# A change to a kernel

A Trainium2 kernel in raw Bass. Each change is traced through the code before it is run; then its result is given, and at the end why.

## The inputs

From the reference program:

~~~python
D_MODEL = 1024
BATCH = 1
SEQ = 256
DEPTH = 2
N_MIXERS = 2
EPS = 1e-6
GLA_HEADS = 4
GLA_DK = D_MODEL // 2 // GLA_HEADS
GLA_DV = D_MODEL // GLA_HEADS
GLA_GATE_RANK = 16
GLA_GATE_NORM = 16.0
GLA_CHUNK = 64
GLA_IN = 2 * GLA_HEADS * GLA_DK + 2 * GLA_HEADS * GLA_DV + GLA_GATE_RANK
MOBA_HEADS = 8
MOBA_HD = D_MODEL // MOBA_HEADS
MOBA_BLOCK = 256
MOBA_TOPK = 3
MOBA_QCHUNK = 64
MOBA_IN = 3 * MOBA_HEADS * MOBA_HD
ROPE_THETA = 10000.0
D_FF = 4 * D_MODEL
N_GLA_LAYERS = (DEPTH + 1) // 2
N_MOBA_LAYERS = DEPTH // 2
kernel_name = "hybrid_gla_moba_adaln_trunk"
_drawn_inputs = setup_inputs
def setup_inputs(seed: int = 0) -> dict:
    key = jax.random.key(seed)
    ks = jax.random.split(key, 20)
    D = D_MODEL
    nrm = lambda k, shape, fan_in: jax.random.normal(k, shape, jnp.float32) * (fan_in ** -0.5)
    x = jax.random.normal(ks[0], (BATCH, SEQ, D), jnp.float32)
    c = jax.random.normal(ks[1], (BATCH, D), jnp.float32)
    positions = jnp.broadcast_to(jnp.arange(SEQ, dtype=jnp.int32), (BATCH, SEQ))
    return {
        "x": x,
        "c": c,
        "positions": positions,
        "ada_w": nrm(ks[2], (DEPTH, D, 6 * D), D),
        "ada_b": 0.01 * jax.random.normal(ks[3], (DEPTH, 6 * D), jnp.float32),
        "norm_mix_g": 1.0 + 0.05 * jax.random.normal(ks[4], (DEPTH, D), jnp.float32),
        "norm_mlp_g": 1.0 + 0.05 * jax.random.normal(ks[5], (DEPTH, D), jnp.float32),
        "gla_w_in": nrm(ks[6], (N_GLA_LAYERS, D, GLA_IN), D),
        "gla_w_gate_up": nrm(ks[7], (N_GLA_LAYERS, GLA_GATE_RANK, GLA_HEADS * GLA_DK), GLA_GATE_RANK),
        "gla_b_gate": 0.01 * jax.random.normal(ks[8], (N_GLA_LAYERS, GLA_HEADS * GLA_DK), jnp.float32),
        "gla_onorm_g": 1.0 + 0.05 * jax.random.normal(ks[9], (N_GLA_LAYERS, GLA_DV), jnp.float32),
        "gla_w_out": nrm(ks[10], (N_GLA_LAYERS, GLA_HEADS * GLA_DV, D), GLA_HEADS * GLA_DV),
        "moba_w_in": nrm(ks[11], (N_MOBA_LAYERS, D, MOBA_IN), D),
        "moba_q_norm_g": 1.0 + 0.05 * jax.random.normal(ks[12], (N_MOBA_LAYERS, MOBA_HD), jnp.float32),
        "moba_k_norm_g": 1.0 + 0.05 * jax.random.normal(ks[13], (N_MOBA_LAYERS, MOBA_HD), jnp.float32),
        "moba_w_out": nrm(ks[14], (N_MOBA_LAYERS, MOBA_HEADS * MOBA_HD, D), MOBA_HEADS * MOBA_HD),
        "mlp_w1": nrm(ks[15], (DEPTH, D, D_FF), D),
        "mlp_w2": nrm(ks[16], (DEPTH, D_FF, D), D_FF),
    }
def setup_inputs(seed=0):
    import zlib
    import numpy as np
    out = dict(_drawn_inputs(seed))
    spreads = {}
    factors = {'gla_b_gate': 8.0, 'moba_q_norm_g': 8.0, 'moba_k_norm_g': 8.0}
    for name, (base, spread) in spreads.items():
        noise = np.random.default_rng([zlib.crc32(name.encode()), seed]).standard_normal(out[name].shape)
        drawn = base * np.exp(spread * noise) if base else spread * noise
        out[name] = __import__('jax').numpy.asarray(drawn.astype(out[name].dtype))
    for name, factor in factors.items():
        out[name] = (out[name] * factor).astype(out[name].dtype)
    return out
~~~

## The kernel

This version passes the check below. Parts that the changes do not touch are left out, as marked.

~~~python
from contextlib import ExitStack
import concourse.bass as bass
from concourse import mybir
F32 = mybir.dt.float32
F32R = mybir.dt.float32r
I32 = mybir.dt.int32
ALU = mybir.AluOpType
ACT = mybir.ActivationFunctionType
X_AXIS = mybir.AxisListType.X
P = 128
TB = 2
COLS = 512
# ... lines 13 to 21 left out
def trunk_kernel(nc, x_d, c_d, pos_d, ada_w, ada_b, mix_g, mlp_g, gla_in, gla_up, gla_bg, gla_og,
                 gla_out, moba_in, moba_qg, moba_kg, moba_out, w1_d, w2_d, eye_d, keep_d, amask_d,
                 restart_d, invf_d, out_d):
    DEPTH, D = mix_g.shape
    KC = D // P
    SEQ = x_d.shape[1]
    RANK, HDK = gla_up.shape[1:]
    DV = gla_og.shape[1]
    GH = gla_out.shape[1] // DV
    DK = HDK // GH
# ... lines 32 to 36 left out
    assert (SEQ, D, DK, HD, DV) == (TB * P, 1024, P, P, 256) and D == 2 * COLS and 2 * GH == MH
# ... lines 38 to 46 left out
    with ctx:
        def sb(name, shape, dt=F32):
            return ctx.enter_context(nc.sbuf_tensor(name, shape, dt))
        def sem(name):
            return ctx.enter_context(nc.semaphore(name))
        w_raw = sb("w_raw", [P, RAW, 2, UNIT])
        w_hi = sb("w_hi", [P, SPLIT, UNIT], F32R)
        w_lo = sb("w_lo", [P, SPLIT, UNIT], F32R)
        ada_raw = sb("ada_raw", [P, 2, KC // 2, COLS])
        ada_acc = sb("ada_acc", [P, ADA_ACC, COLS])
        x = sb("x", [P, TB, D])
        a_hi = sb("a_hi", [P, KC, SEQ], F32R)
        a_lo = sb("a_lo", [P, KC, SEQ], F32R)
        m_hi = sb("m_hi", [P, HC, SEQ], F32R)
        m_lo = sb("m_lo", [P, HC, SEQ], F32R)
        gates = sb("gates", [P, 2, D])
        eye = sb("eye", [P, P])
        keep = sb("keep", [P, P], I32)
        ones = sb("ones", [P, P])
        rows = sb("rows", [P, P])
        cols = sb("cols", [P, P])
        sel = sb("sel", [P, 1])
        c_act = sb("c_act", [P, KC])
        modc = sb("modc", [P, DEPTH, 4, KC])
        stat = sb("stat", [P, 192])
# ... lines 72 to 80 stand in the diff
        ARENA = 14 * K1 + 512
        arena = sb("arena", [P, ARENA])
        def area(at, *shape):
# ... lines 84 to 86 left out
            assert at + n <= ARENA
            v = arena[:, at:at + n]
# ... lines 89 to 94 left out
        hT = area(2 * K1, KC, SEQ)
# ... lines 96 to 102 left out
        g_z = area(6 * K1, GH, SEQ)
        k_tailT = area(6 * K1, GH, SEQ)
        g_t = area(7 * K1, GH, SEQ)
        g_e = area(8 * K1, GH, SEQ)
        att = area(8 * K1, TB, GH, P)
        g_i = area(9 * K1, GH, SEQ)
        k_inv = area(10 * K1, GH, SEQ)
        q_dec = area(11 * K1, GH, SEQ)
        k_tail = area(12 * K1, TB, GH, DK)
        g_s = area(3 * K1, GH, SEQ)
        state = [None, area(7 * K1, GH, DV), area(9 * K1, GH, DV), area(6 * K1, GH, DV)]
        restart = area(12 * K1, GH * NCH, L)
# ... lines 115 to 126 left out
        c_rows = area(2 * K1, P)[0:KC]
        ada_pre = [area((4 + 2 * i) * K1, KC // 2, COLS) for i in range(4)]
        ada_row = [area(13 * K1, 2, COLS)[0:97], area(10 * K1, 2, COLS)[0:97]]
        ps = ctx.enter_context(nc.psum_tensor("ps", [P, 8, COLS], F32))
# ... lines 131 to 136 left out
        vec_in, glr_in, out_sem = sem("vec_in"), sem("glr_in"), sem("out_sem")
        x_in = [sem(f"x_in{i}") for i in range(TB)]
        tab_in, con_in = sem("tab_in"), sem("con_in")
        gb_in = [sem(f"gb_in{i}") for i in range(DEPTH)]
# ... lines 141 to 147 stand in the diff
        row_ok = sem("row_ok")
        col_T = sem("col_T")
        c_in, c_T, c_ok = sem("c_in"), sem("c_T"), sem("c_ok")
# ... lines 151 to 164 left out
        z_p, kT_p, qT_p, kt_p, att_p, u_p, o_p, glr_p = (sem("z_p"), sem("kT_p"), sem("qT_p"), sem("kt_p"),
                                                         sem("att_p"), sem("u_p"), sem("o_p"), sem("glr_p"))
        glr_ok, z_ok, ez_ok, G_ok, eG_ok, kd_ok, qd_ok = (sem("glr_ok"), sem("z_ok"), sem("ez_ok"), sem("G_ok"),
# ... lines 168 to 174 stand in the diff
        s_p, mx_ok, ex_ok, pn_ok, pT_p, pT_ok = (sem("s_p"), sem("mx_ok"), sem("ex_ok"), sem("pn_ok"),
                                                 sem("pT_p"), sem("pT_ok"))
        C_MIX, C_MLP = 0, DEPTH * KC
        C_BG = C_MLP + DEPTH * KC
        C_AB = C_BG + GH
        N_ROWS = C_AB + DEPTH * 4 * KC
# ... lines 181 to 185 left out
        N_PAIRS = [0, 4, 12, 20]
        A_NORM, A_OUT = [0, 8, 16, 28], [4, 24]
        def tile(tb):
            return slice(tb * P, (tb + 1) * P)
# ... lines 190 to 205 left out
        def _(pool):
            def vec(at, n, src):
                nc.gpsimd.dma_start(rows[at:at + n, :], src).then_inc(vec_in, 16)
            vec(C_MIX, DEPTH * KC, mix_g.rearrange("l (k p) -> (l k) p", p=P))
            vec(C_MLP, DEPTH * KC, mlp_g.rearrange("l (k p) -> (l k) p", p=P))
            vec(C_BG, GH, gla_bg[0, :].rearrange("(k p) -> k p", p=P))
            for l in range(DEPTH):
# ... lines 213 to 224 stand in the diff
            nc.gpsimd.dma_start(restart.rearrange("p a b -> p (a b)"), restart_d.to_broadcast([P, GH * SEQ])
                                ).then_inc(con_in, 16)
            nc.gpsimd.dma_start(keep[:, :], keep_d).then_inc(con_in, 16)
            nc.gpsimd.dma_start(onorm[:, :], gla_og.to_broadcast([P, DV])).then_inc(con_in, 16)
            nc.gpsimd.dma_start(amask[:, :], amask_d).then_inc(con_in, 16)
# ... lines 230 to 235 stand in the diff
                                    ).then_inc(ada_sw_in[half], 16)
            for l, first, end in ((0, 5, 12), (1, 0, 7)):
# ... lines 238 to 241 left out
            with pool.Fori(7, 11) as n:
                for half in range(2):
                    pool.wait_ge(ada_pe, 2 * n - 2 * 7 + 8 + half + 1)
# ... lines 245 to 249 left out
        def _(sp):
            def load_ada(b, half):
                if b == 3:
                    sp.wait_ge(ada_pe, half + 1)
# ... lines 254 to 328 left out
        def _(pe):
            mm, tr = nc.tensor.matmul, nc.tensor.transpose
# ... lines 331 to 334 left out
            def project(u0, banks, a_wait=None, side={}):
                for u in range(4):
                    pe.wait_ge(lo_made, u0 + u + 1)
                    if a_wait is not None:
# ... lines 339 to 347 left out
            def project_tiles(u0, banks, a_wait=None, side={}, y_done=False):
                for tb in range(TB):
                    for u in range(4):
                        if tb == 0:
                            pe.wait_ge(lo_made, u0 + u + 1)
                        if a_wait is not None:
# ... lines 354 to 371 left out
            def ada_rows(b, half, bank):
# ... lines 373 to 384 left out
                z.then_inc(ada_pe, 1)
            def ada_cols(i, bank, c0=0):
                pe.wait_ge(row_ok, i + 1)
                for q in range(4):
                    z = mm(ps[:, bank, c0 + q:c0 + q + 1], ada_row[i // 4][:, i % 2, q * P:(q + 1) * P],
                           sel[0:97, :], start=True, stop=True)
                z.then_inc(col_T, 1)
            def fin_gate(b, bank):
                pe.wait_ge(ada_mac, 8 * (ada_turn(b) + 1))
                mm(ps[:, bank, :], ones[:, :], ada_acc[:, acc_slot(b)], start=True, stop=True).then_inc(gate_p, 1)
            def turn_norm(v, tb):
# ... lines 396 to 398 left out
                for k in range(KC):
                    bank, at = chunk_at(v, k)
# ... lines 401 to 403 left out
            def first_norm():
# ... lines 405 to 407 left out
                pe.wait_ge(set_up, 3)
# ... lines 409 to 417 left out
            def turn_o(pair):
                pe.wait_ge(in_out, 10 + 2 * pair)
                pe.wait_ge(ot_ok, pair + 1)
# ... lines 421 to 436 left out
            def mlp(l):
# ... lines 438 to 461 left out
                def down(u0, j, first):
                    for u in range(4):
# ... lines 464 to 466 left out
                        for tb in range(TB):
                            for h in range(2):
                                z = three(ps[:, y_bank(1, h, tb), :], m_hi[:, u, tile(tb)], m_lo[:, u, tile(tb)],
                                          u, slice(h * COLS, (h + 1) * COLS), first and u == 0, False)
# ... lines 471 to 485 left out
                for tb in range(TB if l + 1 < DEPTH else 1):
                    for u in range(4):
# ... lines 488 to 491 left out
                        for h in range(2):
                            z = three(ps[:, y_bank(1, h, tb), :], m_hi[:, u, tile(tb)], m_lo[:, u, tile(tb)],
                                      u, slice(h * COLS, (h + 1) * COLS), False, u == 3)
# ... lines 495 to 504 left out
                for h in range(2 if l + 1 == DEPTH else 0):
                    for u in range(4):
                        z = three(ps[:, y_bank(1, h, 1), :], m_hi[:, u, tile(1)], m_lo[:, u, tile(1)],
                                  u, slice(h * COLS, (h + 1) * COLS), False, u == 3)
                        if h == 1:
                            z.then_inc(unit_used, 1)
                    if h == 0:
# ... lines 512 to 520 stand in the diff
                    for h in range(GH):
                        z = mm(ps[:, h // 2, (h % 2) * SEQ:(h % 2 + 1) * SEQ], glr_up[:, h * DK:(h + 1) * DK],
                               glrT[:, :], start=True, stop=True)
                    z.then_inc(z_p, 1)
                def turn_tok(which, bank, done):
                    for h in range(GH):
# ... lines 527 to 529 left out
                    z.then_inc(done, 1)
                def turn_k():
                    pe.wait_ge(in_out, 2)
# ... lines 533 to 539 stand in the diff
                    for tb in range(TB):
                        for h in range(GH):
                            z = tr(ps[:, 2 + tb, h * DK:(h + 1) * DK], k_tailT[:, h, tile(tb)], eye[:, :])
                    z.then_inc(kt_p, 1)
                def scores():
                    pe.wait_ge(qd_ok, 1)
                    for tb in range(TB):
                        for h in range(GH):
                            z = mm(ps[:, tb, h * P:(h + 1) * P], k_inv[:, h, tile(tb)], q_dec[:, h, tile(tb)],
                                   start=True, stop=True)
                    z.then_inc(att_p, 1)
                def update(h):
# ... lines 552 to 558 left out
                    for c in range(NCH - 1):
                        q = slice(64 * (c % 2), 64 * (c % 2) + 64)
                        z = mm(ps[:, 2 * (h % 2) + c % 2, (c // 2) * DV:(c // 2 + 1) * DV],
                               k_tail[q, c // 2, h, :], g_v[q, c // 2, h * DV:(h + 1) * DV], start=True, stop=True)
                    z.then_inc(u_p, 1)
                def output(pair):
                    pe.wait_ge(st_ok, 3 + pair)
                    for tb in range(TB):
                        for h in (2 * pair, 2 * pair + 1):
                            o = ps[:, 2 * pair + tb, (h % 2) * DV:(h % 2 + 1) * DV]
                            z = mm(o, att[:, tb, h, :], g_v[:, tb, h * DV:(h + 1) * DV], start=True, stop=True)
                            for c in (2 * tb, 2 * tb + 1):
                                if c == 0:
                                    continue
                                q = slice(64 * (c % 2), 64 * (c % 2) + 64)
                                z = mm(o[q], q_dec[:, h, c * L:(c + 1) * L], state[c][:, h, :],
                                       start=False, stop=True, skip_group_check=True)
                    z.then_inc(o_p, 1)
# ... lines 577 to 585 stand in the diff
                        if n == 0:
                            pe.wait_ge(a_ok, u + 1)
                        if (n, u) == (0, 2):
                            pe.wait_ge(mod_red, 4)
                        for k in range(2):
                            for tb in range(TB):
# ... lines 592 to 608 stand in the diff
                turn_o(0)
                pe.wait_ge(on_ok, 2)
                for i in range(2):
                    fin_gate(4 + i, 2 + i)
            def moba():
# ... lines 614 to 617 left out
                def rows(i, half):
                    if i == 0:
                        pe.wait_ge(set_up, 4)
                    elif half == 0:
                        ada_cols(3 + i, 1, 4 * (i - 1))
# ... lines 623 to 634 left out
                def scores(h):
# ... lines 636 to 640 left out
                    mm(ps[:, h % 2, 0:P], b_qT[:, h, 0:P], b_kT[:, h, 0:P], start=True, stop=True)
                    mm(ps[:, h % 2, P:3 * P], b_qT[:, h, P:2 * P], b_kT[:, h, :], start=True, stop=True
# ... lines 643 to 650 left out
                def values(h):
                    pe.wait_ge(pT_ok, h + 1)
                    o = ps[:, 4 + h // 2, (h % 2) * SEQ:(h % 2 + 1) * SEQ]
                    mm(o, b_v[:, 0, h * HD:(h + 1) * HD], b_pT[:, h % 4, 0:SEQ], start=True, stop=True)
                    z = mm(o[:, P:2 * P], b_v[:, 1, h * HD:(h + 1) * HD], b_pT[:, h % 4, SEQ:3 * P],
# ... lines 656 to 658 left out
                sides = [{}, {0: gate1}] + [{3: (lambda n=n: turn_rot(n))} for n in range(4)]
# ... lines 660 to 686 left out
            tr(ps[:, 4, 0:KC], c_rows[:, :], eye[0:KC, 0:KC]).then_inc(c_T, 1)
# ... lines 688 to 697 left out
        def _(act):
            A = nc.scalar.activation
            steps = [0]
            def link(ins):
                steps[0] += 1
                ins.then_inc(act_step, 1)
                act.wait_ge(act_step, steps[0])
            def hi(u, c, round_):
# ... lines 706 to 709 left out
                A(w_hi[:, c % SPLIT], w_raw[:, c // 2, c % 2], ACT.Copy).then_inc(hi_made, 1)
            def hi_at(u):
                hi(u, u % 8, u // 8)
            def squares(v, tb):
# ... lines 714 to 718 left out
                A(xn[:, tb], x[:, tb], ACT.Square, accum_out=stat[:, S_SS + i:S_SS + i + 1]).then_inc(ss_ok, 1)
                act.wait_ge(ss_ok, i + 1)
                A(stat[:, S_LN + i:S_LN + i + 1], stat[:, S_SS + i:S_SS + i + 1], ACT.Ln, scale=1.0 / D,
                  bias=eps[:, :]).then_inc(ln_ok, 1)
                act.wait_ge(ln_ok, i + 1)
                A(stat[:, S_R0 + i:S_R0 + i + 1], stat[:, S_LN + i:S_LN + i + 1], ACT.Exp, scale=-0.5
                  ).then_inc(r0_ok, 1)
            def modulate(v, ts, i0, quarters=range(4)):
                l, s = v // 2, v % 2
                for q in quarters:
                    act.wait_ge(mod_ok, 2 + v if v else 1 + q // 2)
                    act.wait_ge(xT_ok, i0 + 2 * (q // 2) + 1)
                    k = 2 * q
                    bank, at = chunk_at(v, k)
                    A(hT[:, k, ts], ps[:, bank, at + ts.start:at + ts.stop], ACT.Identity,
                      scale=modc[:, l, 2 * s + 1, k:k + 1], bias=modc[:, l, 2 * s, k:k + 1]).then_inc(hA_ok, 1)
                    act.wait_ge(hA_ok, i0 + q + 1)
                    act.wait_ge(hD_ok, i0 + q + 1)
                    A(a_hi[:, k:k + 2, ts], hT[:, k:k + 2, ts], ACT.Copy).then_inc(ahi_ok, 1)
            def ada_out(i):
                act.wait_ge(ada_pe, 2 * i + 2)
                if i >= 2:
                    act.wait_ge(col_T, i - 1)
                A(ada_row[i // 4][:, i % 2], ps[0:97, (6, 7, 0, 1, 0)[min(i, 4)], :], ACT.Copy).then_inc(row_ok, 1)
            def modulate_tile(v, tb, quarters):
                l, s = v // 2, v % 2
                i0, ts = N_PAIRS[v] + 4 * tb, tile(tb)
                act.wait_ge(mod_ok, 2 + v)
                for q in quarters:
                    act.wait_ge(xT_ok, i0 + 2 * (q // 2) + 2)
                    for k in (2 * q, 2 * q + 1):
                        bank, at = chunk_at(v, k)
                        z = A(hT[:, k, ts], ps[:, bank, at + ts.start:at + ts.stop], ACT.Identity,
                              scale=modc[:, l, 2 * s + 1, k:k + 1], bias=modc[:, l, 2 * s, k:k + 1])
                    z.then_inc(hA_ok, 1)
                    act.wait_ge(hA_ok, i0 + q + 1)
                    A(a_hi[:, 2 * q:2 * q + 2, ts], hT[:, 2 * q:2 * q + 2, ts], ACT.Copy).then_inc(ahi_ok, 1)
            def first_norm():
                for tb in range(TB):
# ... lines 758 to 771 stand in the diff
                for u in range(3):
                    hi_at(u0 + u)
# ... lines 774 to 776 left out
                hi_at(u0 + 3)
                modulate_tile(v, 1, range(4))
            def o_hi(l):
                for q in range(4):
                    act.wait_ge(oT_ok, 4 * l + q + 1)
                    A(a_hi[:, 2 * q:2 * q + 2], ps[:, 4 + q, :], ACT.Copy).then_inc(ahi_ok, 1)
            def read_in(l, n, dst, func=ACT.Copy):
                act.wait_ge(unit_used, FIRST_DONE[n] if l == 0 and n < 2 else mix_base[l] + 4 * n + 4)
                for tb in range(TB):
                    A(dst[tb], ps[:, in_bank(n, tb), :], func).then_inc(in_out, 1)
# ... lines 787 to 796 stand in the diff
                    A(g_i, g_s, ACT.Exp, scale=-1.0 / 16).then_inc(eG_ok, 1)
                    A(g_t, g_t, ACT.Exp, scale=1.0 / 16).then_inc(eG_ok, 1)
                    A(g_e, g_s, ACT.Exp, scale=1.0 / 16).then_inc(eG_ok, 1)
                def tail():
                    act.wait_ge(kt_p, 1)
                    for tb in range(TB):
                        z = A(k_tail[:, tb], ps[:, 2 + tb, :].rearrange("p (h d) -> p h d", h=GH), ACT.Copy)
                    z.then_inc(kt_ok, 1)
                def o_squares(pair):
                    act.wait_ge(o_p, pair + 1)
                    for tb in range(TB):
                        for h in (2 * pair, 2 * pair + 1):
                            j = S_O + 4 * tb + h
                            A(o_tok[:, tb, h * DV:(h + 1) * DV],
                              ps[:, 2 * pair + tb, (h % 2) * DV:(h % 2 + 1) * DV],
                              ACT.Square, accum_out=stat[:, j:j + 1]).then_inc(oss_ok, 1)
                def o_root():
                    act.wait_ge(oss_ok, 8)
                    link(A(stat[:, S_O + 8:S_O + 16], stat[:, S_O:S_O + 8], ACT.Ln, scale=1.0 / DV, bias=eps[:, :]))
                    A(stat[:, S_O + 16:S_O + 24], stat[:, S_O + 8:S_O + 16], ACT.Exp, scale=-0.5).then_inc(or0_ok, 1)
                def silu_set():
                    nc.scalar.preload_act_table_set(SETS_SILU_SIN)
# ... lines 819 to 828 stand in the diff
                    (3, 3): [lambda: read_in(0, 2, [g_v[:, tb, 0:COLS] for tb in range(TB)])],
                    (4, 3): [lambda: read_in(0, 3, [g_v[:, tb, COLS:D] for tb in range(TB)])],
                    (5, 2): [lambda: o_squares(0)],
                    (5, 3): [lambda: o_squares(1), o_root],
                    (6, 0): [silu_set,
# ... lines 834 to 840 stand in the diff
                            t()
                o_hi(0)
                ln_exp_set()
            def moba():
                def stats(n):
# ... lines 846 to 853 left out
                    for tb in range(TB):
                        for h in range(4):
                            j = st + 4 * tb + h
                            z = A(b_sq[:, tb, h * HD:(h + 1) * HD], tok[:, tb, h * HD:(h + 1) * HD],
# ... lines 858 to 860 left out
                    link(A(stat[:, st + 8:st + 16], stat[:, st:st + 8], ACT.Ln, scale=1.0 / HD, bias=eps[:, :]))
                    A(stat[:, st + 16:st + 24], stat[:, st + 8:st + 16], ACT.Exp, scale=-0.5).then_inc(br0_ok, 1)
                def read_rot(n):
                    act.wait_ge(rT_p, n + 1)
                    dst = (b_kT, b_qT)[n % 2]
                    for i in range(2):
                        z = A(dst[:, 4 * (n // 2) + 2 * i:4 * (n // 2) + 2 * i + 2],
                              ps[:, 2 + i, :].rearrange("p (h t) -> p h t", h=2), ACT.Copy)
# ... lines 869 to 872 left out
                for n in range(4):
                    tasks.setdefault((n + 2, 3), []).append(lambda n=n: ada_out(4 + n))
                    tasks.setdefault((n + 1, 3), []).append(lambda n=n: stats(n))
                    tasks.setdefault((n + 3 if n < 3 else 6, 3 if n == 3 else 0), []).append(lambda n=n: read_rot(n))
                tasks[5, 3] = [lambda: read_v(0), lambda: ada_out(7)]
                tasks[(6, 3)] = [lambda: read_v(1), lambda: read_rot(3)]
                tasks[1, 0] = [sines]
                for n in range(1, 7):
                    for u in range(4):
                        hi_at(mix_base[1] + 4 * n + u)
                        for t in tasks.get((n, u), []):
                            t()
                def exps(h):
                    act.wait_ge(mx_ok, 2 * h + 2)
                    for i, (a, b) in enumerate(((0, P), (P, 3 * P))):
                        j = S_MX + 6 * h + i
                        z = A(b_p[:, h % 4, a:b], b_p[:, h % 4, a:b], ACT.Exp, scale=-1.0, bias=stat[:, j:j + 1],
                              accum_out=stat[:, j + 2:j + 3])
                    z.then_inc(ex_ok, 1)
                def read_pT(h):
# ... lines 893 to 895 left out
                    A(b_pT[:, h % 4], ps[:, 2 + h % 2, 0:3 * P], ACT.Copy).then_inc(pT_ok, 1)
# ... lines 897 to 905 left out
            def mlp(l):
                base, m0 = mlp_base[l], l * NJ
                def relus():
                    act.wait_ge(unit_used, base + 4)
                    for tb in range(TB):
                        A(relu[:, tb], ps[:, tb, :], ACT.Relu).then_inc(relu_ok, 1)
                def squares_of(j, b, src):
                    if not (isinstance(j, int) and m0 + j == 0):
                        act.wait_ge(m_ok, 2 * (m0 + j) - 1 + b)
                    A(sq[:, 2 * b:2 * b + 2], src, ACT.Square).then_inc(sq_ok, 1)
# ... lines 916 to 919 left out
                def hidden(j, u_done):
                    act.wait_ge(unit_used, u_done)
                    act.wait_ge(sq_ok, 2 * (m0 + j))
                    for b in range(2):
                        A(relu_c[:, 2 * b:2 * b + 2], ps[:, 2 * b:2 * b + 2, 0:SEQ], ACT.Relu).then_inc(relu_ok, 1)
# ... lines 925 to 946 left out
            def sines():
# ... lines 948 to 950 left out
                A(r_w[:, 4:6, 0:n], r_w[:, 2:4, 0:n], ACT.Sin).then_inc(sc_ok, 1)
# ... lines 952 to 954 left out
            A(c_act[:, :], ps[:, 4, 0:KC], ACT.Silu).then_inc(c_ok, 1)
            nc.scalar.preload_act_table_set(SETS_LN_EXP)
            act.wait_ge(set_up, 2)
# ... lines 958 to 968 left out
        def _(dve):
            V = nc.vector
            steps = [0]
            def link(ins):
                steps[0] += 1
                ins.then_inc(dve_step, 1)
                dve.wait_ge(dve_step, steps[0])
            def lo(u, c):
                dve.wait_ge(hi_made, u + 1)
                V.tensor_tensor(w_lo[:, c % SPLIT], w_raw[:, c // 2, c % 2], w_hi[:, c % SPLIT].bitcast(F32),
                                ALU.subtract).then_inc(lo_made, 1)
            def lo_at(u):
                lo(u, u % 8)
            def ada(b, half, acc=None):
                acc = ada_acc[:, acc_slot(b)] if acc is None else acc
                t = ada_turn(b)
                dve.wait_ge(ada_sw_in[half], 16 * (b - 3))
                raw = ada_raw[:, half]
                for k in range(4):
                    w, s = raw[:, k], c_act[:, 4 * half + k:4 * half + k + 1]
                    if half == 0 and k == 0:
                        z = V.tensor_scalar(acc, w, s, None, ALU.mult)
                    else:
                        dve.wait_ge(ada_mac, 8 * t + 4 * half + k)
                        z = V.scalar_tensor_tensor(acc, w, s, acc, op0=ALU.mult, op1=ALU.add)
                    z.then_inc(ada_mac, 1)
            def first_mods(i, b, bank):
                vec, h = b // 2, slice(4 * (b % 2), 4 * (b % 2) + 4)
                m = modc[:, 0, vec, h]
                dve.wait_ge(col_T, i + 1)
                at = C_AB + vec * KC + h.start
                V.tensor_tensor(m, ps[:, bank, 0:4], cols[:, at:at + 4], ALU.add).then_inc(mod_red, 1)
                if vec == 1:
                    dve.wait_ge(mod_red, i + 1)
                    g = C_MIX + h.start
                    V.scalar_tensor_tensor(m, m, 1.0, cols[:, g:g + 4], op0=ALU.add, op1=ALU.mult
                                           ).then_inc(mod_ok, 1)
            def mods(v, bank):
# ... lines 1007 to 1011 left out
                at = C_AB + (4 * l + 2 * s) * KC
                V.tensor_tensor(modc[:, l, 2 * s:2 * s + 2].rearrange("p a k -> p (a k)"), ps[:, bank, 0:2 * KC],
                                cols[:, at:at + 2 * KC], ALU.add).then_inc(mod_red, 1)
                dve.wait_ge(mod_red, 4 + v)
                g = (C_MLP if s else C_MIX) + l * KC
                m = modc[:, l, 2 * s + 1]
                V.scalar_tensor_tensor(m, m, 1.0, cols[:, g:g + KC], op0=ALU.add, op1=ALU.mult
                                       ).then_inc(mod_ok, 1)
            def gate(i, bank):
# ... lines 1021 to 1023 left out
                V.tensor_tensor(g, ps[:, bank, :], g, ALU.add).then_inc(gate_ok, 1)
            def newton(r, v, b, r0):
                link(V.tensor_tensor(b, v, r0, ALU.mult))
                link(V.tensor_tensor(b, b, r0, ALU.mult))
                link(V.tensor_scalar(b, b, -0.5, 1.5, ALU.mult, ALU.add))
                link(V.tensor_tensor(r, r0, b, ALU.mult))
            def scaled(v, tb):
                i = 2 * v + tb
                dve.wait_ge(ss_ok, i + 1)
                ss, r0, ms, b = [stat[:, a + i:a + i + 1] for a in (S_SS, S_R0, S_V, S_B)]
                link(V.tensor_scalar(ms, ss, 1.0 / D, EPS, ALU.mult, ALU.add))
                dve.wait_ge(r0_ok, i + 1)
# ... lines 1036 to 1042 stand in the diff
                    k = 2 * q + 1
                    bank, at = chunk_at(v, k)
                    dve.wait_ge(xT_ok, i0 + 2 * (q // 2) + 2)
# ... lines 1046 to 1058 stand in the diff
                dve.wait_ge(vec_T, 1)
                V.tensor_copy(cols[:, 0:N_ROWS], ps[:, 5, 0:N_ROWS]).then_inc(vec_ok, 1)
                dve.wait_ge(vec_ok, 1)
                for i in range(2):
                    first_mods(i, ADA_FIRST[i], 4 + i)
# ... lines 1064 to 1072 stand in the diff
            def norm(v):
                l, s = v // 2, v % 2
                u0 = (mix_base, mlp_base)[s][l]
                def low(tb, q):
                    a_low(A_NORM[v] + 4 * tb + q, q, hT[:, 2 * q:2 * q + 2, tile(tb)], tile(tb))
                scaled(v, 0)
                lo_at(u0)
# ... lines 1080 to 1083 left out
                lo_at(u0 + 1)
                low(0, 1)
                lo_at(u0 + 2)
# ... lines 1087 to 1089 left out
                lo_at(u0 + 3)
                for q in range(4):
                    low(1, q)
            def a_low(i, q, src, ts):
                dve.wait_ge(ahi_ok, i + 1)
                V.tensor_tensor(a_lo[:, 2 * q:2 * q + 2, ts], src, a_hi[:, 2 * q:2 * q + 2, ts].bitcast(F32),
                                ALU.subtract).then_inc(a_ok, 1)
            def o_low(l, qs=range(4)):
                for q in qs:
                    a_low(A_OUT[l] + q, q, ps[:, 4 + q, :].rearrange("p (c t) -> p c t", c=2), slice(0, SEQ))
            def residual(mlp_, s, half, tb, last):
                cs = slice(half * COLS, (half + 1) * COLS)
                t = xn[:, tb, cs]
                link(V.tensor_tensor(t, ps[:, y_bank(mlp_, half, tb), :], gates[:, s, cs], ALU.mult))
                z = V.tensor_tensor(x[:, tb, cs], x[:, tb, cs], t, ALU.add)
                if last:
                    z.then_inc(x_new, 1)
            def out_project(l):
                for u in range(4):
                    lo_at(mix_base[l] + 28 + u)
# ... lines 1110 to 1115 left out
                dve.wait_ge(y_ok, 2 * l + 1)
                residual(0, 0, 1, 0, True)
# ... lines 1118 to 1132 stand in the diff
                    G = g_s.rearrange("p h (c i) -> p (h c) i", i=L)
                    V.tensor_tensor(g_t.rearrange("p h (c i) -> p (h c) i", i=L),
                                    G[:, :, L - 1:L].to_broadcast([P, GH * NCH, L]), G, ALU.subtract).then_inc(G_ok, 1)
                def keys():
                    dve.wait_ge(kT_p, 1)
                    dve.wait_ge(eG_ok, 2)
                    for i in range(2):
                        kT = ps[:, 2 + i, :].rearrange("p (h t) -> p h t", h=2)
                        V.tensor_tensor(k_inv[:, 2 * i:2 * i + 2], kT, g_i[:, 2 * i:2 * i + 2], ALU.mult)
                        z = V.tensor_tensor(k_tailT[:, 2 * i:2 * i + 2], kT, g_t[:, 2 * i:2 * i + 2], ALU.mult)
                    z.then_inc(kd_ok, 1)
                def queries():
                    dve.wait_ge(qT_p, 1)
                    dve.wait_ge(eG_ok, 3)
                    V.tensor_copy(dec[:, :, :], g_e.rearrange("p h (c i) -> p h c i", i=L)[:, :, :, L - 1])
                    for i in range(2):
                        qT = ps[:, i, :].rearrange("p (h t) -> p h t", h=2)
# ... lines 1150 to 1158 stand in the diff
                    for tb in range(TB):
                        z = V.copy_predicated(att[:, tb], keep[:, None, :].to_broadcast([P, GH, P]),
                                              ps[:, tb, :].rearrange("p (h q) -> p h q", h=GH))
                    z.then_inc(att_ok, 1)
                def states(h):
                    dve.wait_ge(u_p, h + 1)
                    b = 2 * (h % 2)
                    link(V.tensor_copy(state[1][:, h], ps[:, b, 0:DV]))
                    link(V.scalar_tensor_tensor(state[2][:, h], state[1][:, h], dec[:, h, 1:2], ps[:, b + 1, 0:DV],
                                                op0=ALU.mult, op1=ALU.add))
                    V.scalar_tensor_tensor(state[3][:, h], state[2][:, h], dec[:, h, 2:3], ps[:, b, DV:2 * DV],
                                           op0=ALU.mult, op1=ALU.add).then_inc(st_ok, 1)
                def o_scales():
                    dve.wait_ge(or0_ok, 1)
                    ss, r0, v, b, r = [stat[:, S_O + a:S_O + a + 8] for a in (0, 16, 24, 32, 40)]
                    link(V.tensor_scalar(v, ss, 1.0 / DV, EPS, ALU.mult, ALU.add))
                    newton(r, v, b, r0)
                def normed(pair):
                    r = stat[:, S_O + 40:S_O + 48]
                    for tb in range(TB):
                        for h in (2 * pair, 2 * pair + 1):
                            z = V.scalar_tensor_tensor(o_tok[:, tb, h * DV:(h + 1) * DV],
                                                       ps[:, 2 * pair + tb, (h % 2) * DV:(h % 2 + 1) * DV],
                                                       r[:, 4 * tb + h:4 * tb + h + 1], onorm[:, :],
                                                       op0=ALU.mult, op1=ALU.mult)
                    z.then_inc(on_ok, 1)
                def gated(pair):
                    cs = slice(pair * COLS, (pair + 1) * COLS)
                    dve.wait_ge(in_out, 10 + 2 * pair)
                    dve.wait_ge(on_ok, pair + 1)
                    for tb in range(TB):
# ... lines 1190 to 1204 stand in the diff
                            t()
                        if (n, u) in adas:
                            ada(*adas[n, u])
# ... lines 1208 to 1212 left out
                for half in range(2):
                    ada(9, half)
            def moba():
                def cosines(n):
# ... lines 1217 to 1221 left out
                    for tb in range(TB):
                        V.tensor_tensor(b_t[:, tb].rearrange("p (h d) -> p h d", h=4),
                                        b_tok[n % 2][:, tb].rearrange("p (h d) -> p h d", h=4),
                                        t[:, tb:tb + 1].to_broadcast([P, 4, HD]), ALU.mult).then_inc(dve_step, 1)
                        steps[0] += 1
                def rotate(n):
                    t = tab[:, 1 - n % 2, 1].rearrange("p (a s d) -> p a s d", a=TB, s=2)
                    for tb in range(TB):
                        src = b_tok[n % 2][:, tb].rearrange("p (h s d) -> p h s d", h=4, s=2)
                        dst = b_u[:, tb].rearrange("p (h s d) -> p h s d", h=4, s=2)
                        for s in range(2):
                            z = V.tensor_tensor(dst[:, :, s], src[:, :, 1 - s],
                                                t[:, tb, s:s + 1].to_broadcast([P, 4, HD // 2]), ALU.mult)
                    z.then_inc(tok_used, 1)
                    dve.wait_ge(tok_used, n + 1)
                    link(V.tensor_tensor(b_t, b_t, b_u, ALU.add))
                def scale(n):
# ... lines 1239 to 1241 left out
                    link(V.tensor_scalar(v, ss, 1.0 / HD, EPS, ALU.mult, ALU.add))
# ... lines 1243 to 1245 left out
                    V.tensor_tensor(b_r.rearrange("p a (h d) -> p (a h) d", h=4),
                                    b_t.rearrange("p a (h d) -> p (a h) d", h=4),
                                    r[:, :, None].to_broadcast([P, 8, HD]), ALU.mult).then_inc(rot_ok, 1)
# ... lines 1249 to 1252 left out
                for n in range(4):
                    tasks[n + 2, 0] = [lambda n=n: cosines(n)]
                    tasks[n + 2, 1] = [lambda n=n: rotate(n)]
                    tasks[n + 2, 2] = [lambda n=n: scale(n)]
# ... lines 1257 to 1285 left out
            def mlp(l):
                base, m0 = mlp_base[l], l * NJ
                def hidden(j, used, first=False):
# ... lines 1289 to 1293 left out
                    for b in range(2):
                        dve.wait_ge(mhi_ok, 2 * (m0 + j) + b + 1)
                        V.tensor_tensor(m_lo[:, 2 * b:2 * b + 2], sq[:, 2 * b:2 * b + 2],
                                        m_hi[:, 2 * b:2 * b + 2].bitcast(F32), ALU.subtract).then_inc(m_ok, 1)
# ... lines 1298 to 1382 left out
            V.memset(ones[:, :], 1.0).then_inc(set_up, 1)
# ... lines 1384 to 1386 left out
            z.then_inc(set_up, 1)
            V.memset(ps[:, 6:8, :], 0.0).then_inc(set_up, 1)
# ... lines 1389 to 1403 left out
def kernel(**inputs):
# ... lines 1405 to 1409 left out
    after = i[:, None] <= i[None, :]
# ... lines 1411 to 1432 left out
~~~

## The check

Each version is built for the chip and then run in the instruction-level simulator with its race detector on. The run must end, and the outputs must be finite and agree with the reference within bounds. A version can fail by a data race, a semaphore race, a deadlock, NaN or inf, wrong values, a read of memory that it has not written, or a refusal by the build. The simulator fills memory that was never written with NaN and refuses most reads of bytes that still belong to an earlier tile.

## Change 1, to the kernel above

~~~diff
--- before.py
+++ after.py
@@ -72,9 +72,9 @@
         eps = sb("eps", [P, 1])
         onorm = sb("onorm", [P, DV])
         amask = sb("amask", [P, 3 * P])
-        glr_w = sb("glr_w", [P, KC, RANK])
-        glr_up = sb("glr_up", [RANK, HDK])
-        glrT = sb("glrT", [RANK, SEQ])
+        glr_w = sb("glr_w", [P, KC, 32])
+        glr_up = sb("glr_up", [P, HDK])
+        glrT = sb("glrT", [P, SEQ])
         dec = sb("dec", [P, GH, NCH])
         pos_i = sb("pos_i", [P, TB], I32)
         K1 = 1024
@@ -141,7 +141,7 @@
         hi_made, lo_made = sem("hi_made"), sem("lo_made")
         unit_used = sem("unit_used")
         ada_mac = sem("ada_mac")
-        set_up = sem("set_up")
+        set_up, pool_set = sem("set_up"), sem("pool_set")
         ada_sw_in = [sem(f"ada_sw_in{i}") for i in range(2)]
         ada_pre_in = [sem(f"ada_pre_in{i}") for i in range(4)]
         ada_pe = sem("ada_pe")
@@ -168,7 +168,7 @@
                                                           sem("eG_ok"), sem("kd_ok"), sem("qd_ok"))
         kt_ok, zero_ok, att_ok, st_ok, oss_ok, or0_ok = (sem("kt_ok"), sem("zero_ok"), sem("att_ok"), sem("st_ok"),
                                                          sem("oss_ok"), sem("or0_ok"))
-        on_ok, ot_ok = sem("on_ok"), sem("ot_ok")
+        on_ok, ot_ok, za_ok = sem("on_ok"), sem("ot_ok"), sem("za_ok")
         tok_used, tab_ok = sem("tok_used"), sem("tab_ok")
         bss_ok, br0_ok, rot_ok, rT_p, rT_ok = (sem("bss_ok"), sem("br0_ok"), sem("rot_ok"), sem("rT_p"),
                                                sem("rT_ok"))
@@ -213,12 +213,16 @@
                 for s in range(2):
                     vec(C_AB + (2 * l + s) * 2 * KC, 2 * KC,
                         ada_b[l, 3 * s * D:(3 * s + 2) * D].rearrange("(k p) -> k p", p=P))
+            nc.gpsimd.memset(glr_w[:, :, :], 0.0).then_inc(pool_set, 1)
+            nc.gpsimd.memset(glr_up[:, :], 0.0).then_inc(pool_set, 1)
+            pool.wait_ge(pool_set, 2)
             pool.wait_ge(ada_pe, 4)
             with nc.allow_non_contiguous_dma(reason="sixteen columns"):
-                nc.gpsimd.dma_start(glr_w[:, :, :],
+                nc.gpsimd.dma_start(glr_w[:, :, 0:RANK],
                                     gla_in[0, :, gla_in.shape[2] - RANK:].rearrange("(k p) n -> p k n", p=P)
                                     ).then_inc(glr_in, 16)
-            nc.gpsimd.dma_start(glr_up[:, :], gla_up[0]).then_inc(glr_in, 16)
+            for k in range(4):
+                nc.gpsimd.dma_start(glr_up[32 * k:32 * k + RANK, :], gla_up[0]).then_inc(glr_in, 16)
             for half in range(2):
                 pool.wait_ge(ada_pe, 6 + half + 1)
                 nc.gpsimd.dma_start(ada_raw[:, half], ada_part(4, half)).then_inc(ada_sw_in[half], 16)
@@ -230,6 +234,9 @@
             for s in range(2):
                 nc.gpsimd.dma_start(gates[:, s], ada_b[0:1, (3 * s + 2) * D:(3 * s + 3) * D].to_broadcast([P, D])
                                     ).then_inc(gb_in[0], 16)
+            pool.wait_ge(ada_pe, 8)
+            pool.wait_ge(qd_ok, 1)
+            nc.gpsimd.memset(att[:, :, :, :], 0.0).then_inc(zero_ok, 1)
             def load(l, n, half):
                 src = ada_w[l, half * 4 * P:(half + 1) * 4 * P, bass.ds(n * COLS, COLS)]
                 nc.gpsimd.dma_start(ada_raw[:, half], src.rearrange("(k p) n -> p k n", p=P)
@@ -512,9 +519,10 @@
                         z.then_inc(y_ok, 1)
             def gla():
                 def glr():
-                    pe.wait_ge(glr_in, 32)
+                    pe.wait_ge(glr_in, 80)
                     for k in range(KC):
-                        z = mm(ps[0:RANK, 0, 0:SEQ], glr_w[:, k, :], hT[:, k, :], start=k == 0, stop=k == KC - 1)
+                        j = k % 4
+                        z = mm(ps[32 * j:32 * j + 32, 0, 0:SEQ], glr_w[:, k, :], hT[:, k, :], start=k < 4, stop=k >= 4)
                     z.then_inc(glr_p, 1)
                 def logits():
                     pe.wait_ge(glr_ok, 1)
@@ -533,7 +541,8 @@
                     turn_tok(0, 2, kT_p)
                 def turn_q():
                     pe.wait_ge(in_out, 4)
-                    pe.wait_ge(z_ok, 1)
+                    pe.wait_ge(z_ok, GH)
+                    pe.wait_ge(za_ok, GH)
                     turn_tok(1, 0, qT_p)
                 def turn_tail():
                     pe.wait_ge(kd_ok, 1)
@@ -577,9 +586,8 @@
                 def second_rows(i):
                     for half in range(2):
                         ada_rows(ADA_FIRST[i], half, i - 2)
-                def second_cols():
-                    for i in range(2, 4):
-                        ada_cols(i, i - 2)
+                def second_cols(i):
+                    ada_cols(i, i - 2)
                 def first_blocks(sides):
                     for s, (n, u) in enumerate(FIRST):
                         pe.wait_ge(lo_made, mix_base[0] + s + 1)
@@ -592,17 +600,19 @@
                                 z = three(ps[:, in_bank(n, tb), :], a_hi[:, 2 * u + k, tile(tb)],
                                           a_lo[:, 2 * u + k, tile(tb)], s % SPLIT, slice(k * COLS, (k + 1) * COLS),
                                           u == 0 and k == 0, u == 3 and k == 1)
+                            if (s, k) in sides:
+                                sides[s, k]()
                         z.then_inc(unit_used, 1)
-                        if s in sides:
-                            sides[s]()
+                        if (s, 2) in sides:
+                            sides[s, 2]()
                 sides = [None, None,
                          {0: turn_k, 1: turn_q, 3: turn_tail},
                          {0: scores, 2: lambda: update(0), 3: lambda: update(1)},
                          {0: lambda: update(2), 1: lambda: update(3), 2: lambda: output(0), 3: lambda: output(1)},
                          {}]
                 pe.wait_ge(mod_red, 2)
-                first_blocks({1: lambda: second_rows(2), 3: lambda: (second_rows(3), second_cols()),
-                              5: glr, 6: logits})
+                first_blocks({(1, 2): lambda: second_rows(2), (2, 2): lambda: second_rows(3),
+                              (3, 0): lambda: (second_cols(2), second_cols(3)), (5, 2): glr, (6, 2): logits})
                 for n in range(2, 6):
                     pe.wait_ge(in_out, 2 * (n - 1))
                     project(mix_base[0] + 4 * n, (in_bank(n, 0), in_bank(n, 1)), None, sides[n])
@@ -758,14 +768,18 @@
                     squares(0, tb)
                 for i in range(2):
                     ada_out(i)
-                for u in range(2):
-                    hi_at(u)
-                modulate(0, slice(0, SEQ), 0, range(2))
+                for q in range(2):
+                    hi_at(q)
+                    modulate(0, slice(0, SEQ), 0, (q,))
                 for u in range(2, 4):
                     hi_at(u)
-                for i in range(2, 4):
-                    ada_out(i)
+                ada_out(2)
+                for u in range(4, 6):
+                    hi_at(u)
+                ada_out(3)
                 modulate(0, slice(0, SEQ), 0, range(2, 4))
+                for u in range(6, 8):
+                    hi_at(u)
             def norm(v):
                 u0 = (mix_base, mlp_base)[v % 2][v // 2]
                 squares(v, 0)
@@ -787,10 +801,16 @@
             def gla():
                 def glr():
                     act.wait_ge(glr_p, 1)
-                    A(glrT[:, :], ps[0:RANK, 0, 0:SEQ], ACT.Copy).then_inc(glr_ok, 1)
+                    A(glrT[:, :], ps[:, 0, 0:SEQ], ACT.Copy).then_inc(glr_ok, 1)
                 def softplus():
-                    act.wait_ge(z_ok, 1)
-                    link(A(g_t, g_t, ACT.Exp))
+                    act.wait_ge(z_p, 1)
+                    for h in range(GH):
+                        if h == 2:
+                            act.wait_ge(z_ok, 2)
+                        A(g_t[:, h], ps[:, h // 2, (h % 2) * SEQ:(h % 2 + 1) * SEQ], ACT.Abs,
+                          bias=cols[:, C_BG + h:C_BG + h + 1]).then_inc(za_ok, 1)
+                    act.wait_ge(za_ok, GH)
+                    link(A(g_t, g_t, ACT.Exp, scale=-1.0))
                     A(g_t, g_t, ACT.Ln, bias=1.0).then_inc(ez_ok, 1)
                 def decays():
                     act.wait_ge(G_ok, 1)
@@ -819,10 +839,10 @@
                 def ln_exp_set():
                     nc.scalar.preload_act_table_set(SETS_LN_EXP)
                 def k_in():
+                    glr()
                     read_in(0, 0, [g_tok[:, 0, tb] for tb in range(TB)])
-                    glr()
                 tasks = {
-                    (2, 1): [k_in],
+                    (2, 0): [k_in],
                     (2, 2): [softplus],
                     (2, 3): [lambda: read_in(0, 1, [g_tok[:, 1, tb] for tb in range(TB)]), decays],
                     (3, 2): [tail],
@@ -834,7 +854,7 @@
                              lambda: read_in(0, 4, [silu_r[:, tb, 0:COLS] for tb in range(TB)], ACT.Silu)],
                     (6, 2): [lambda: read_in(0, 5, [silu_r[:, tb, COLS:D] for tb in range(TB)], ACT.Silu)],
                 }
-                for n in range(1, 7):
+                for n in range(2, 7):
                     for u in range(4):
                         hi_at(mix_base[0] + 4 * n + u)
                         for t in tasks.get((n, u), []):
@@ -1036,7 +1056,7 @@
                 link(V.scalar_tensor_tensor(b, r0, ms, r0, op0=ALU.mult, op1=ALU.mult))
                 link(V.tensor_scalar(b, b, -0.5, 1.5, ALU.mult, ALU.add))
                 V.tensor_scalar(xn[:, tb], x[:, tb], r0, b, ALU.mult, ALU.mult).then_inc(xn_ok, 1)
-            def modulate(v, ts, i0, a0, quarters=range(4), after=None):
+            def modulate(v, ts, i0, a0, quarters=range(4), before=None):
                 l, s = v // 2, v % 2
                 dve.wait_ge(mod_ok, 2 + v if v else 1 + quarters[0] // 2)
                 def odd(q):
@@ -1046,13 +1066,12 @@
                     V.tensor_scalar(hT[:, k, ts], ps[:, bank, at + ts.start:at + ts.stop],
                                     modc[:, l, 2 * s + 1, k:k + 1], modc[:, l, 2 * s, k:k + 1],
                                     ALU.mult, ALU.add).then_inc(hD_ok, 1)
-                odd(quarters[0])
                 for q in quarters:
-                    if q + 1 in quarters:
-                        odd(q + 1)
+                    odd(q)
+                for q in quarters:
+                    if before is not None:
+                        before(q)
                     a_low(a0 + q, q, hT[:, 2 * q:2 * q + 2, ts], ts)
-                    if after is not None:
-                        after(q)
             def first_norm():
                 for tb in range(TB):
                     scaled(0, tb)
@@ -1064,9 +1083,13 @@
                 modulate(0, slice(0, SEQ), 0, 0, range(2), lo_at)
                 for u in range(2, 4):
                     lo_at(u)
+                for u in range(4, 6):
+                    lo_at(u)
                 for i in range(2, 4):
                     first_mods(i, ADA_FIRST[i], i - 2)
                 modulate(0, slice(0, SEQ), 0, 0, range(2, 4))
+                for u in range(6, 8):
+                    lo_at(u)
             def zero_rows():
                 dve.wait_ge(a_ok, A_NORM[2] + 8)
                 V.memset(ps[:, 0, :], 0.0).then_inc(set_up, 1)
@@ -1118,15 +1141,16 @@
             def gla():
                 def logits():
                     dve.wait_ge(z_p, 1)
-                    for h in range(GH):
-                        z = V.tensor_scalar(g_z[:, h], ps[:, h // 2, (h % 2) * SEQ:(h % 2 + 1) * SEQ],
-                                            cols[:, C_BG + h:C_BG + h + 1], None, ALU.add)
-                    link(z)
-                    V.scalar_tensor_tensor(g_t, g_z, -1.0, g_z, op0=ALU.mult, op1=ALU.min).then_inc(z_ok, 1)
+                    for h in (2, 3, 0, 1):
+                        if h == 0:
+                            dve.wait_ge(za_ok, 2)
+                        V.tensor_scalar(g_z[:, h], ps[:, h // 2, (h % 2) * SEQ:(h % 2 + 1) * SEQ],
+                                        cols[:, C_BG + h:C_BG + h + 1], 0.0, ALU.add, ALU.min).then_inc(z_ok, 1)
                 def cumulate():
+                    dve.wait_ge(z_ok, GH)
                     dve.wait_ge(ez_ok, 1)
                     dve.wait_ge(con_in, 64)
-                    link(V.scalar_tensor_tensor(g_z, g_z, 0.0, g_t, op0=ALU.min, op1=ALU.subtract))
+                    link(V.tensor_tensor(g_z, g_z, g_t, ALU.subtract))
                     flat = "p h t -> p (h t)"
                     link(V.tensor_tensor_scan(g_s.rearrange(flat), restart.rearrange("p a b -> p (a b)"),
                                               g_z.rearrange(flat), 0.0, ALU.mult, ALU.add))
@@ -1150,9 +1174,6 @@
                         z = V.scalar_tensor_tensor(q_dec[:, 2 * i:2 * i + 2], qT, float(DK) ** -0.5,
                                                    g_e[:, 2 * i:2 * i + 2], op0=ALU.mult, op1=ALU.mult)
                     z.then_inc(qd_ok, 1)
-                def zero():
-                    dve.wait_ge(qd_ok, 1)
-                    V.memset(att[:, :, :, :], 0.0).then_inc(zero_ok, 1)
                 def masked():
                     dve.wait_ge(zero_ok, 1)
                     dve.wait_ge(att_p, 1)
@@ -1190,15 +1211,16 @@
                         z = V.tensor_tensor(o_tok[:, tb, cs], o_tok[:, tb, cs], silu_r[:, tb, cs], ALU.mult)
                     z.then_inc(ot_ok, 1)
                 tasks = {
-                    (2, 1): [logits], (2, 2): [cumulate], (2, 3): [keys], (3, 1): [queries, zero],
+                    (2, 1): [logits], (2, 2): [cumulate], (2, 3): [keys], (3, 1): [queries],
                     (3, 3): [masked], (4, 1): [lambda: states(0)], (4, 2): [lambda: states(1)],
                     (5, 0): [lambda: states(2)], (5, 1): [lambda: states(3)],
                     (5, 3): [o_scales, lambda: normed(0)],
                     (6, 0): [lambda: normed(1), lambda: gated(0)],
                 }
-                slots = [(1, 3), (2, 0), (3, 0), (3, 1), (3, 2), (3, 3), (4, 0), (4, 2), (5, 0), (5, 2)]
-                adas = {at: (4 + i // 2, i % 2) for i, at in enumerate(slots)}
-                for n in range(1, 7):
+                slots = [(2, 0), (3, 1), (3, 2), (4, 0), (4, 2), (4, 3), (5, 0), (5, 2), (6, 1)]
+                ada(4, 0)
+                adas = {at: (4 + (i + 1) // 2, (i + 1) % 2) for i, at in enumerate(slots)}
+                for n in range(2, 7):
                     for u in range(4):
                         lo_at(mix_base[0] + 4 * n + u)
                         for t in tasks.get((n, u), []):
~~~

### Trace

1. Hunks in order, facts only.
 - `glr_w` grows to `[P, KC, 32]`; `glr_up` and `glrT` grow to 128 partitions.
 - New semaphores `pool_set` and `za_ok`.
 - Pool: zero fill of `glr_w`/`glr_up`, a `pool_set` wait, four copies of `gla_up`, then a memset of `att` behind `ada_pe` 8 and `qd_ok` 1.
 - PE: `glr` in four column tiles of bank 0, `glr_in` 80, new `turn_q` waits, sides keyed `(s, k)`.
 - ACT: `first_norm` reordered to cover units 0..7, `glrT` copied over 128 partitions, `softplus` reads PSUM with Abs, `k_in` moved to (2,0), loop from n=2.
 - DVE: `modulate` order, units 4..7 in `first_norm`, `logits` as min in order 2,3,0,1, `zero` removed, `ada` slots moved.

2. Pool setup. `pool.wait_ge(pool_set, 2)` follows two memsets with one increment each, so both fills land before the DMAs that overwrite parts of them. `glr_in` receives 1 + 4 = 5 DMAs, 5·16 = 80, matching `pe.wait_ge(glr_in, 80)`. That is the full total, so no partial mixture can satisfy it. Columns 16..31 of `glr_w` and rows 16..31 of each quadrant of `glr_up` stay zero, written. SBUF grows by 512 bytes per partition: the other two tensors had the same free size, and the allocation reserves all partitions anyway.

3. Is `glr` correct in four tiles? k=0..3 start quadrants 0..3; k=4..7 go to j=0..3 with `start=False`. Outputs are 32 rows at partitions 0, 32, 64, 96. The Trainium skill's PSUM page says that a first matmul clears bits only in the quadrants it writes, so k=1 does not clear quadrant 0 and k=4 adds to k=0. The TensorE page gives these start partitions as legal column tiles. All 128 rows of `ps[:, 0, 0:SEQ]` are written, so the ACT copy sees no stale rows. The second matmul contracts 128 rows, and the four copies of `gla_up` sum the four partials. Values agree.

4. First-norm order: can it cycle? Slot count first: `project_tiles` waits `lo_made` for four units at tb=0 before tb=1, so the passing code needs at least four split slots. Take 4, so reuse of a slot by unit u needs `unit_used` u−3.
 - ACT: hi 0, quarter 0, hi 1, quarter 1, hi 2, 3, `ada_out(2)`, hi 4, 5, `ada_out(3)`, quarters 2 and 3, hi 6, 7.
 - DVE: odd 0, odd 1, lo 0, a_low 0, lo 1, a_low 1, lo 2..5, `first_mods(2)`, `first_mods(3)`, second half, lo 6, 7.
 - `ada_out(2)` needs `ada_pe` 6, from the side after s=1. hi 4 and 5 need `unit_used` 1 and 2. `ada_out(3)` needs `ada_pe` 8, from the side (2,2). PE at (3,0) needs `row_ok` 3 and 4, both supplied without unit 3 being finished.
 - `col_T` 3 and 4 free the DVE. `mod_ok` 2 frees ACT quarters 2 and 3. hi 6 and 7 need `unit_used` 3 and 4, which s=2 and s=3 give.
 No cycle.

5. Does moving lo 4 and 5 ahead of the second half remove an ordering? Formerly `lo_made` 6 followed every a_low; now it does not. `glr` at (5,2) reads all of `hT`, so it needs an `a_ok` 4 wait by s=5. That wait is `pe.wait_ge(a_ok, u + 1)` under `n == 0`. The list `FIRST` is left out. If it runs (0,0),(0,1),(1,0),(1,1),(0,2),(0,3),..., s=5 waits `a_ok` 4. Likewise s=1 waits `a_ok` 2 before `second_rows(2)` writes bank 0. An alternating list would expose both places. Nothing printed shows that list; the placement of `glr` directly after s=5 fits the first form. This remains a residual doubt, not a finding.

6. Column side in mid-unit: `second_cols` writes banks 0 and 1 between k=0 and k=1 of s=3. Its rows have been read, since `ada_cols` waits `row_ok` 3 and 4. `z` of `first_blocks` is a local of that function, so the `unit_used` increment still attaches to the k=1 matmul. At (0,2) PE waits `mod_red` 4, so bank 0 has been read by DVE before `glr` overwrites it.

7. Bank sharing in `softplus` and `logits`. ACT reads bank 0 for h=0,1 while DVE reads bank 1 for h=2,3. ACT at h=2 waits `z_ok` 2; DVE at h=0 waits `za_ok` 2. The engines then exchange banks, so the collision warned about on the PSUM page is avoided. Before `turn_q` refills banks 0 and 1, PE waits `z_ok` 4 and `za_ok` 4, closing both readers.

8. Does that exchange deadlock across slots? DVE sits in (2,1) waiting for ACT in (2,2). ACT reaches it after hi of unit 10, which needs `unit_used` 7, and after `k_in`, which needs `glr_p` (s=5) and `FIRST_DONE[0]`. PE gets through s=6 with lo 6 already made and through `logits` with `glr_ok`, now issued first in `k_in`. Nothing there needs DVE past (2,1). `cumulate` then gets `ez_ok`, ACT decays get `G_ok`, and `in_out` 4 comes from (2,3), whose hi 11 needs `unit_used` 8, given by s=7.

9. Operands and values. `cols` is newly read by ACT: DVE writes it, waits `vec_ok`, then increments `mod_red` and `mod_ok`, and ACT has waited on `mod_ok`. Abs is listed in every table set by the Trainium skill's ScalarE page, so the loaded set serves it. `min(z+b, 0) − ln(1 + exp(−|z+b|))` is the same log-sigmoid as before. ACT waits `za_ok` 4 before the in-place Exp, and DVE waits `z_ok` 4 before subtracting. `g_t` is first written after `z_p`, past PE's reads of `ada_pre`.

10. `att` on Pool. It covers 8K..9K words, shared with `g_e` and with `ada_pre[2]` (8K..10K). `ada_pe` 8 closes the PE reads of `ada_pre`; `qd_ok` closes the reads of `g_e` by `queries`, and the ACT writes behind them by `eG_ok` 3. The operand is SBUF, legal for Pool. `masked` waits `zero_ok` 1, so the removed block leaves no orphan wait.

11. The Pool queue now stalls until `queries`. Loads before it include `ada_part(4, *)`, `restart`, `keep`, `onorm`, `amask` (4·16 = `con_in` 64) and the layer-0 gates. `ada(4,0)` and `ada(4,1)` need only those. The first later load is block 5; `ada(5,0)` sits at (3,1), where tasks run before `ada`, so `queries` has already been issued. The slots give i=0 → (4,1), i=4 → (6,1), i=8 → (8,1): with `ada(4,0)` that is ten, the former sequence. No cycle.

12. Weighing. The counts, banks, aliases and slot order all close on printed lines. The riskiest new access is the shared PSUM read in `softplus`/`logits`, closed by `act.wait_ge(z_ok, 2)` and `dve.wait_ge(za_ok, 2)`. The remaining doubt is the unseen `FIRST` order in step 5, where a race would appear. The forecast is a pass.

Verdict before the run: it passes the check (chance of passing: 77 in 100).

### Result

The version passed the check. It also gave the right result on a Trainium2 chip.

## Why change 1 passed

A near version failed with a data race:

~~~text
PsumBankConflict: PSUM bank conflict (core 0): Activation READ(ps) and the earlier DVE READ(ps) both use PSUM bank 0, partitions 0-31, and nothing orders them: the earlier instruction is DVE instruction #51 and engine Activation is only synchronized with DVE instructions through #38.
Prior Instruction I-3745 : DVE TensorScalarPtr out=[dt.float32@arena_set+6400:[[14848, 128], [1, 256]]] in=[dt.float32@ps_set+256:[[4096, 128], [1, 256]], dt.float32@cols_set+33:[[128, 128], [1, 1]], 0] op0=AluOpType.add reverse0=False op1=AluOpType.min reverse1=False apply_transpose=False is_tensor_scalar_addr=False is_scalar_tensor_tensor=False is_tensor_tensor_scan=False negate_second_output=False 
[cut]
~~~

From that version to this one:

~~~diff
--- before.py
+++ after.py
@@ -542,5 +542,5 @@
                 def turn_q():
                     pe.wait_ge(in_out, 4)
-                    pe.wait_ge(z_ok, 1)
+                    pe.wait_ge(z_ok, GH)
                     pe.wait_ge(za_ok, GH)
                     turn_tok(1, 0, qT_p)
@@ -806,7 +806,8 @@
                     act.wait_ge(z_p, 1)
                     for h in range(GH):
-                        z = A(g_t[:, h], ps[:, h // 2, (h % 2) * SEQ:(h % 2 + 1) * SEQ], ACT.Abs,
-                              bias=cols[:, C_BG + h:C_BG + h + 1])
-                        z.then_inc(za_ok, 1)
+                        if h == 2:
+                            act.wait_ge(z_ok, 2)
+                        A(g_t[:, h], ps[:, h // 2, (h % 2) * SEQ:(h % 2 + 1) * SEQ], ACT.Abs,
+                          bias=cols[:, C_BG + h:C_BG + h + 1]).then_inc(za_ok, 1)
                     act.wait_ge(za_ok, GH)
                     link(A(g_t, g_t, ACT.Exp, scale=-1.0))
@@ -1141,10 +1142,11 @@
                 def logits():
                     dve.wait_ge(z_p, 1)
-                    for h in range(GH):
-                        z = V.tensor_scalar(g_z[:, h], ps[:, h // 2, (h % 2) * SEQ:(h % 2 + 1) * SEQ],
-                                            cols[:, C_BG + h:C_BG + h + 1], 0.0, ALU.add, ALU.min)
-                    z.then_inc(z_ok, 1)
+                    for h in (2, 3, 0, 1):
+                        if h == 0:
+                            dve.wait_ge(za_ok, 2)
+                        V.tensor_scalar(g_z[:, h], ps[:, h // 2, (h % 2) * SEQ:(h % 2 + 1) * SEQ],
+                                        cols[:, C_BG + h:C_BG + h + 1], 0.0, ALU.add, ALU.min).then_inc(z_ok, 1)
                 def cumulate():
-                    dve.wait_ge(z_ok, 1)
+                    dve.wait_ge(z_ok, GH)
                     dve.wait_ge(ez_ok, 1)
                     dve.wait_ge(con_in, 64)
~~~

The easiest place to break is the log-sigmoid input, where ACT (`softplus`) and DVE (`logits`) both read `ps[:, h // 2, ...]` once `z_p` reaches 1. Heads 0 and 1 lie in bank 0, heads 2 and 3 in bank 1.

The near version ran both engines through `for h in range(GH)` with nothing between them. Its message names an Activation READ and a DVE READ on bank 0, partitions 0-31. The DVE instruction reads `ps_set+256` and `cols_set+33`: the second half of bank 0 and `C_BG + 1`, so h=1. Activation was synchronized with DVE only through #38, while that read is #51.

In the passing version DVE starts with heads 2 and 3 while ACT takes 0 and 1. `act.wait_ge(z_ok, 2)` holds ACT off bank 1 until DVE has finished there. `dve.wait_ge(za_ok, 2)` holds DVE off bank 0 until ACT has finished. Each DVE read now increments `z_ok`, as each ACT read already incremented `za_ok`, and `cumulate` waits for all GH.

The deciding rule is on the Trainium skill's PSUM page and in the message: two engines may not use one bank and quadrant unordered, reads against reads included. That page reports such collisions on trn2; the near version on a chip is not run.

The trace in hindsight. Step 7 decided it and names the pair, the banks and both waits that the near version lacked. Step 12 is false in "all close on printed lines": step 4 takes four split slots ("Take 4") although the definition of `SPLIT` is left out, and step 5 leaves the list `FIRST` open. Step 8 also rests on `FIRST_DONE[0]`, whose value is left out.

The other numbers recount: `glr_in` 5·16 = 80, `con_in` 4·16 = 64, 512 bytes of growth, unit 10 needing `unit_used` 7 with four slots, ten `ada` calls in the former order. The pass settles, for the simulator, the doubt about `FIRST` in step 5; the chip run reports only a right result.

To carry over. When a second engine is given its own read of a PSUM result, check bank by bank that waits keep the two engines apart, since two reads of the same bank and quadrant also collide.
